# A change to a kernel

A Trainium2 kernel in raw Bass. Each change is traced through the code before it is run; then its result is given, and at the end why.

## The inputs

From the reference program:

~~~python
D_MODEL = 1024
BATCH = 1
SEQ = 512
DEPTH = 2
N_EVEN = (DEPTH + 1) // 2
N_ODD = DEPTH // 2
Q_BLOCK = 128
RMS_EPS = 1e-6
NEG_INF = -1e30
FOX_HEADS = 8
FOX_HEAD_DIM = 64
FOX_WIDTH = FOX_HEADS * FOX_HEAD_DIM
FORGET_BIAS_MEAN = 3.0
MLA_HEADS = 8
MLA_NOPE_DIM = 64
MLA_ROPE_DIM = 32
MLA_V_DIM = 64
MLA_Q_RANK = 384
MLA_KV_RANK = 256
ROPE_THETA = 10000.0
EVEN_IN_WIDTH = 3 * FOX_WIDTH + FOX_HEADS + MLA_Q_RANK + MLA_KV_RANK + MLA_ROPE_DIM
EVEN_MIX_WIDTH = FOX_WIDTH + MLA_HEADS * MLA_V_DIM
DIFF_HEADS = 8
DIFF_HEAD_DIM = 64
DIFF_V_DIM = 2 * DIFF_HEAD_DIM
ODD_IN_WIDTH = 4 * DIFF_HEADS * DIFF_HEAD_DIM + DIFF_HEADS * DIFF_V_DIM
ODD_MIX_WIDTH = DIFF_HEADS * DIFF_V_DIM
D_FF = 2816
CONV_WIDTH = 3
DEPTH_2 = 1
N_MIXERS = 2
DN_HEAD_DIM = 128
DN_HEADS = D_MODEL // DN_HEAD_DIM
DN_WIDTH = DN_HEADS * DN_HEAD_DIM
DN_CONV = 4
DN_CHUNK = 64
DN_IN = 4 * DN_WIDTH + 2 * DN_HEADS
SWA_HEAD_DIM = 64
SWA_HEADS = D_MODEL // SWA_HEAD_DIM
WINDOW = 128
def setup_inputs(seed=0):
    out = dict(first_inputs(seed))
    for name, value in second_inputs(seed + 1).items():
        if name != "x":
            out[name + "_2"] = value
    return out
def setup_inputs(seed=0):
    import zlib
    import numpy as np
    out = dict(_drawn_inputs(seed))
    spreads = {}
    factors = {'odd_lambda_k1': 2.72,
     'ffn_conv_b': 3.096,
     'norm_mix_2': 6.371,
     'norm_mlp_2': 18.443,
     'norm_final_2': 8.071,
     'dn_norm_w_2': 23.086}
    for name, (base, spread) in spreads.items():
        noise = np.random.default_rng([zlib.crc32(name.encode()), seed]).standard_normal(out[name].shape)
        drawn = base * np.exp(spread * noise) if base else spread * noise
        out[name] = jnp.asarray(drawn.astype(out[name].dtype))
    for name, factor in factors.items():
        out[name] = (out[name] * factor).astype(out[name].dtype)
    return out
~~~

## The kernel

This version passes the check below. Parts that the changes do not touch are left out, as marked.

~~~python
from contextlib import ExitStack
import numpy as np
import concourse.bass as bass
import concourse.mybir as mybir
F32 = mybir.dt.float32
F32R = mybir.dt.float32r
LOG_EXP = "natural_log_exp_and_others"
ACT = mybir.ActivationFunctionType
ALU = mybir.AluOpType
AX = mybir.AxisListType
P = 128
SEQ, DM = 512, 1024
KT = DM // P
TT = SEQ // P
H = 8
# ... lines 16 to 72 left out
    def tick(self, name, event=None, by=1):
        s = self.sem(name)
        self.count[name] += by
        if event is not None:
            assert self.open is not None or self.again or event not in self.found, event
            self.found.setdefault(event, (name, self.count[name], 0))
            if self.open is not None:
                self.open.append((event, self.count[name]))
        return s, by
    def at(self, event, i=None):
        if self.known is None:
            return self.sem("first_build"), 1
        name, value, stride = self.known[event]
        if i is None:
            return self.sem(name), value
        return self.sem(name), i * stride + value
# ... lines 89 to 99 left out
        before, self.open = dict(self.count), []
# ... lines 101 to 110 left out
def build(nc, dram, known):
    ctx = ExitStack()
    with ctx:
        ev = Events(nc, ctx, known)
        tick, at = ev.tick, ev.at
        sem = ev.sem
        place = [((nc.sbuf_base + 63) // 64) * 64]
        def sb(name, shape, dt=F32, where=None):
            size = 4 * int(np.prod(shape[1:]))
            if where is None:
                where = place[0]
                place[0] += size
            assert where + size <= nc.sbuf_usable_end, (name, where + size - nc.sbuf_usable_end)
            return nc.alloc_sbuf_tensor_at(name, shape, dt, offset=where)
# ... lines 125 to 127 left out
        hL = sb("hL", [P, KT, SEQ], F32R)
        raw = [sb(f"raw{s}", [P, SLOT]) for s in range(2)]
        wH = [sb(f"wH{s}", [P, SLOT], F32R) for s in range(2)]
        wL = [sb(f"wL{s}", [P, SLOT], F32R) for s in range(2)]
        y_at = place[0]
        y = sb("y", [P, KT, SEQ])
        const = sb("const", [P, 768])
        vec = sb("vec", [P, NVEC])
        sq_at = place[0]
        sq = sb("sq", [P, 2, SEQ])
        ss = sb("ss", [P, SEQ])
        dg = sb("dg", [P, TT, P])
        small = sb("small", [P, 64])
        stat = sb("stat", [P, 64])
        base = place[0]
        ident, ones, window = const[:, 0:P], const[:, P:2 * P], const[:, 2 * P:]
        eps = small[:, 60:61]
        rinv = dg[:].rearrange("p t n -> p (t n)")
        wide_sums = ("ffn_pre0", "ffn_pre1", "mix2", "mlp2")
        def stage(items):
            place[0] = base
            return [sb(*it) for it in items]
        xin, = stage([("xin", [P, TT, DM])])
        xout = sb("xout", [P, TT, DM], F32, base + 4 * 2 * MLP_GROUP * SEQ)
# ... lines 152 to 155 left out
        cqRaw = sb("cqRaw", [P, 5, SEQ], F32, cq_at)
        foxH, foxL = sb("foxH", [P, 4, SEQ], F32R, qF_at), sb("foxL", [P, 4, SEQ], F32R, qF_at + 4 * 4 * SEQ)
        gate_rows = sb("gate_rows", [P, SEQ], F32, qF_at + 4 * 16 * SEQ)
        rank_inverse = sb("rank_inverse", [P, 2, SEQ], F32, qF_at + 4 * 18 * SEQ)
        qM, kM = sb("qM", [P, H, SEQ], F32, h_at), sb("kM", [P, H, SEQ], F32, h_at + 4 * H * SEQ)
        mH, mL, ft = stage([("mH", [P, MLP_GROUP, SEQ], F32R), ("mL", [P, MLP_GROUP, SEQ], F32R), ("ft", [P, 8, SEQ])])
        vO, dist, probO, lamt, dH, dL, qk = stage([
            ("vO", [P, TT, DM]), ("dist", [P, SEQ]), ("probO", [P, 2, 2, 1280]), ("lamt", [P, 128]),
            ("dH", [P, H, SEQ], F32R), ("dL", [P, H, SEQ], F32R), ("qk", [P, 2, 2, SEQ])])
        qkv, S, dconst, tok, lt, dec, attnBlk, kTok = stage([
            ("qkv", [P, 24, SEQ]), ("S", [P, H, P]), ("dconst", [P, 784]), ("tok", [P, 24, 32]),
            ("lt", [P, SEQ]), ("dec", [P, SEQ]), ("attnBlk", [P, 2, 8, P]), ("kTok", [P, 2, 8, P])])
# ... lines 168 to 174 stand in the diff
        wbaH, wbaL = sb("wbaH", [P, P], F32R, kTok_at + 4 * (P + SEQ)), sb("wbaL", [P, P], F32R, kTok_at + 4 * (2 * P + SEQ))
        oH, oL = sb("oH", [P, KT, SEQ], F32R, base), sb("oL", [P, KT, SEQ], F32R, base + 4 * 16 * SEQ)
        wide_at = {"ffn0_up0": (10752, 18944), "ffn1_up0": (10752, 18944), "odd_in": (59456, 20480), "dn_qkv": (59456, 20480)}
        wide = {name: [sb(f"{name}_second{f}", [P, SLOT], F32R, base + at_) for f, at_ in enumerate(ats)] for name, ats in wide_at.items()}
        late_half = {name: [sb(f"{name}_late{f}", [P, SLOT // 2], F32R, base + at_) for f, at_ in enumerate((67648, 28672))]
                     for name in ("odd_in", "dn_qkv")}
        xT = ss
# ... lines 182 to 188 stand in the diff
        gates_raw, gates_abs, gates_log = (tok[:, m:m + 2, :].rearrange("p a b -> p (a b)").rearrange("p (k n) -> p k n", k=8)
                                       for m in (12, 14, 16))
        coef, q_floor, o_sums, o_inv = tok[:, 19, 0:8], tok[:, 20, :], tok[:, 21, :], tok[:, 22, :]
        PT = y[:].rearrange("p (a j) n -> p a j n", a=2)
        bank = [ctx.enter_context(nc.psum_tensor(f"bank{b}", [P, 512], F32)) for b in range(8)]
# ... lines 194 to 228 left out
        def part(a):
            return slice(64 * a, 64 * a + 64)
        def token_half(f):
            return slice(256 * f, 256 * f + 256)
        def chunk(n):
            return slice(64 * n, 64 * n + 64)
        def blocks(ap):
            return ap.rearrange("p (n i) -> p n i", n=8)
        def over_free(cols):
            return cols.unsqueeze(2).to_broadcast([P, 8, 64])
        def over_chunks(m):
            return m.unsqueeze(1).to_broadcast([P, 8, 64])
# ... lines 241 to 319 left out
        def _(sp):
            def load(name, n, j, s):
                w = WIDTH[name]
                sp.dma_start(raw[s][:, 0:w].unsqueeze(1),
                             dram[name].rearrange("u p c -> p u c")[:, bass.ds(j, 1), :]).then_inc(w_in[s], 16)
# ... lines 325 to 331 left out
            def features(k):
                sp.dma_start(x[:, k, :], dram["x"][:, k, :]).then_inc(*tick(f"loaded_x{k}", f"in.x{k}", 16))
            sp.dma_start(vec[:, 0:8], dram["vec"][:, 0:8]).then_inc(*tick("loaded_gain", "in.gain", 16))
# ... lines 335 to 343 left out
            sp.dma_start(raw[1][:, 0:SLOT // 2], dram["even_in"][1, :, 0:SLOT // 2]).then_inc(*tick("second_loaded", "in.second", 16))
            sp.dma_start(raw[1][:, SLOT // 2:], dram["even_in"][1, :, SLOT // 2:]).then_inc(w_in[1], 16)
            sp.dma_start(const[:], dram["const"]).then_inc(*tick("loaded_const", "in.const", 16))
            sp.dma_start(vec[:, 8:], dram["vec"][:, 8:]).then_inc(*tick("loaded_vec", "in.vec", 16))
# ... lines 348 to 371 left out
            for t in range(3):
                for half in range(2):
                    sp.wait_ge(*at(f"out.copied{t}.{half}"))
                sp.dma_start(dram["out"][t * P:(t + 1) * P, :], xout[:, t, :]).then_inc(*tick(f"stored{t}", f"out.stored{t}", 16))
# ... lines 376 to 378 left out
        def _(pe):
            mm = nc.tensor.matmul
# ... lines 381 to 500 left out
            def token_sums(tag, event, i=None):
                pe.wait_ge(*at(event, i))
                if tag in wide_sums:
                    mm(bank[6][:], ones, ss[:], start=True, stop=True).then_inc(*tick("sums_pe", f"{tag}.sum{KT - 1}"))
# ... lines 505 to 597 left out
            def pair_scores(m):
# ... lines 599 to 615 left out
                for e in range(2):
                    if g < 4:
                        q, k = qF[half(e), g, i * P:n], kF[half(e), g, 0:n]
                    else:
                        rows = slice(0, (96, P)[e])
# ... lines 621 to 623 left out
                    mm(bank[2 + e][:, 0:n], q, k, start=True, stop=True).then_inc(*tick("pair_pe", f"pair.scores{m}.{e}"))
# ... lines 625 to 645 left out
            def rank_sum(what, squares):
# ... lines 647 to 649 left out
                mm(bank[7][:], ones, squares, start=True, stop=True).then_inc(*tick("sums_pe", f"{what}.sums"))
# ... lines 651 to 845 left out
            for t, (u, tl, k) in enumerate(begin):
                diff_events(12 * 16 + t)
                if k == 0:
# ... lines 849 to 852 left out
                    else:
                        pe.wait_ge(*at(f"diff.biased{H - 1}.0.1"))
# ... lines 855 to 860 left out
            def squares_summed(what, p, out):
                pe.wait_ge(*at(f"dn.{what}sq{p}"))
                for n in range(8):
                    for e in range(2):
                        o = P * (n % 4) + 64 * e
                        last = mm(out[part(e), n:n + 1], sq[:, n // 4, o:o + 64], ones[:, 0:1], start=True, stop=True)
                last.then_inc(*tick("dn_scalar_pe", f"dn.{what}sum{p}"))
# ... lines 868 to 870 left out
            def third(tl, k):
# ... lines 872 to 875 left out
                if (tl, k) == (0, 7):
                    pe.wait_ge(*at("dn.wba"))
                    for kk in range(KT):
                        c = slice(kk * 16, kk * 16 + 16)
                        last = three(bank[7][0:16, :], (wbaH[:, c], wbaL[:, c]), (hH[:, kk, :], hL[:, kk, :]), kk == 0, kk == KT - 1)
                    last.then_inc(*tick("dn_gate_pe", "dn.ba_rows"))
                if (tl, k) == (1, 5):
                    pe.wait_ge(*at("dn.ba_scaled"))
                    for n in range(8):
                        for e in range(2):
                            last = mm(bank[6][part(e), 8 * n:8 * n + 8], rows16[0:16, chunk(n)], pick16[:, 8 * e:8 * e + 8],
                                      start=True, stop=True)
                    last.then_inc(*tick("dn_gate_pe", "dn.ba"))
                    squares_summed("k", 0, bank[7][:, 0:8])
# ... lines 890 to 904 left out
            def gates(t):
                if t == 4:
                    pe.wait_ge(*at("dn.gates"))
                    mm(bank[6][:, 64:96], prefix, tok[:, 17, :], start=True, stop=True)
                    mm(bank[6][:, 96:128], chunk_mask, tok[:, 17, :], start=True, stop=True)
                    for e in range(2):
# ... lines 911 to 923 stand in the diff
                        last = mm(bank[b][part(e), chunk(n)], key(p, e, n), (key, query)[kind](p, e, n), start=True, stop=True)
                last.then_inc(*tick("dn_prep_pe", event))
            def small(b, left, right, event):
                for n in range(8):
                    for e in range(2):
                        last = mm(bank[b][part(e), chunk(n)], left[part(e), chunk(n)], right[part(e), chunk(n)], start=True, stop=True)
                last.then_inc(*tick("dn_prep_pe", event))
            def to_tokens(p, f, kind, event):
                for n in range(4):
                    last = nc.tensor.transpose(bank[4][:, n * P:(n + 1) * P], (value if kind else keys)(p, 4 * f + n), ident)
                last.then_inc(*tick("dn_prep_pe", event))
            def prep(p, t):
                if t == 0:
                    if p == 0:
                        pe.wait_ge(evac, t0 + 6)
# ... lines 939 to 952 stand in the diff
                    pe.wait_ge(*at(f"dn.din{p}"))
                    pe.wait_ge(*at(f"dn.silu{6 * p + 3}"))
                    grams(p, 2, 1, f"dn.qk{p}")
                for rnd in range(1, 6):
                    if t == 4 + 4 * rnd:
                        pe.wait_ge(*at(f"dn.x{p}.{rnd - 1}"))
                        if rnd == 1:
                            squares_summed("q", p, bank[4][:, 0:8])
                            pe.wait_ge(*at(f"dn.attn{p}"))
                        small(2, lt, xT, f"dn.lx{p}.{rnd}")
                    if t == 6 + 4 * rnd:
                        pe.wait_ge(*at(f"dn.t{p}.{rnd}"))
                        small(3, dec, yT, f"dn.xx{p}.{rnd}")
# ... lines 966 to 971 left out
                if t == 18:
                    pe.wait_ge(*at(f"dn.kt{p}.1"))
                    pe.wait_ge(*at(f"dn.silu{6 * p + 5}"))
# ... lines 975 to 978 left out
            def scan_read(p, n):
                for e in range(2):
# ... lines 981 to 983 left out
                    mm(bank[5 + e][:, P * e:P * e + P], key_query(p, e, n), S[:, 2 * p + e, :], start=True, stop=True)\
                        .then_inc(*tick("scan_pe", f"scan.ws{p}.{n}.{e}"))
            def scan_solve(p, n):
# ... lines 987 to 991 left out
                mm(bank[5][:, 2 * P:3 * P], yBlk[:, p % 2, n, :], R, start=True, stop=True).then_inc(*tick("scan_pe", f"scan.v{p}.{n}"))
            def scan_write(p, n):
# ... lines 994 to 1001 left out
                mm(bank[6][:, 0:P], attnBlk[:, p % 2, n, :], vNew[:], start=True, stop=True).then_inc(*tick("scan_pe", f"scan.at{p}.{n}"))
# ... lines 1003 to 1096 left out
        def _(act):
            def a(out, in_, func, **kw):
                return nc.scalar.activation(out, in_, func, **kw)
# ... lines 1100 to 1125 left out
            def inverse_root(dst, src, n, log, event):
                a(dst, src, ACT.Ln, bias=eps, scale=1.0 / n).then_inc(*tick("norm_act", log))
# ... lines 1128 to 1314 left out
            act.wait_ge(*at("in.eps"))
# ... lines 1316 to 1319 left out
            act.dma_start(rope[:], dram["rope"]).then_inc(*tick("loaded_rope", "in.rope", 16))
            def gate_bias(g):
# ... lines 1322 to 1325 left out
                act.dma_start(cB[:, g % 2, :, :], dram["gate_rows"][2 * g:2 * g + 2, :].unsqueeze(0).to_broadcast([P, 2, SEQ]))\
                    .then_inc(*tick(f"gate_loaded{g}", f"gate.bias{g}", 16))
            act.wait_ge(*at("gate.min"))
            gate_log = prob[0:H, 0, 0:512]
            a(gate_log, misc[0:H, :], ACT.Abs, bias=v("b_forget")[0:H, :]).then_inc(*tick("gate_act", "gate.abs"))
# ... lines 1331 to 1333 left out
            a(gate_log, gate_log, ACT.Ln, bias=1.0).then_inc(*tick("gate_act", "gate.ln"))
            act.wait_ge(*at("gate.rows"))
            act.dma_start(dram["gate_rows"], gate_rows[0:H, :]).then_inc(*tick("gate_stored", "gate.stored", 16))
# ... lines 1337 to 1362 left out
            for t in range(34, 240):
# ... lines 1364 to 1370 left out
                if 146 <= t < 162 and t % 2 == 0:
# ... lines 1372 to 1374 left out
                    if l == 0:
                        act.wait_ge(*at("rope.key"))
                        for e in range(2):
                            rows = slice(64 * (1 - e), 64 * (1 - e) + 32)
# ... lines 1379 to 1406 left out
                if t == 188:
                    act.wait_ge(*at("rope.sin1"))
                    a(small[:, 8:9], eps, ACT.Copy).then_inc(evac, TILES["even_ukv"] + TILES["even_uq"])
# ... lines 1410 to 1445 left out
            act.dma_start(dist[:], dram["dist"]).then_inc(*tick("loaded_dist", "in.dist", 16))
# ... lines 1447 to 1465 left out
            def diff_root(p):
                act.wait_ge(*at(f"diff.mean{2 * p + 1}"))
                a(small[:, 16:24], small[:, 8:16], ACT.Ln, bias=eps, scale=1.0 / P).then_inc(*tick("diff_act", f"diff.log{p}"))
# ... lines 1469 to 1499 left out
            act.dma_start(wba[:], dram["wba"]).then_inc(*tick("loaded_wba", "in.wba", 16))
            act.dma_start(dconst[:], dram["dconst"]).then_inc(*tick("loaded_dconst", "in.dconst", 16))
# ... lines 1502 to 1505 left out
            a(identD[:], ident, ACT.Copy)
            a(maskD[:], dconst[:, 256:320], ACT.Copy).then_inc(*tick("dn_gate_act", "dn.masks"))
            def tap3(l):
                evacuated("dn_qkv", l)
                if l >= 2:
                    act.wait_ge(*at(f"dn.silu{l - 2}"))
                a(y[:, l % 2, :], y[:, 2 + l % 2, :], ACT.Copy, scale=conv_col(3, l)).then_inc(*tick("dn_conv_act", f"dn.tap3.{l}"))
            def silu(l):
                act.wait_ge(*at(f"dn.tap0.{l}"))
                a(home(l), blocks(y[:, l % 2, :]), ACT.Silu).then_inc(*tick("dn_conv_act", f"dn.silu{l}"))
# ... lines 1516 to 1518 left out
            def squares_of(what, p, kind, *clear):
                act.wait_ge(*at(f"dn.silu{6 * p + 2 * kind + 1}"))
                for event in clear:
                    act.wait_ge(*at(event))
                a(sq[:].rearrange("p a (n e i) -> p (a n) e i", n=4, e=2), quarters(p)[:, :, 1:3] if kind == 0 else quarters(p)[:, :, 0:4:3],
# ... lines 1524 to 1530 stand in the diff
                for e in range(2):
                    last = a(key_size[part(1 - e), 8 * p:8 * p + 8], lnss[part(e), p, :], ACT.Exp, scale=0.5)
                last.then_inc(*tick("dn_scalar_act", f"dn.size{p}"))
                a(expo[:, p, 1, :], expo[:, p, 1, :], ACT.Exp).then_inc(*tick("dn_scalar_act", f"dn.expo{p}"))
# ... lines 1535 to 1540 stand in the diff
                act.wait_ge(*at("dn.expabs"))
                a(gates_abs, gates_abs, ACT.Ln, bias=1.0).then_inc(*tick("dn_gate_act", "dn.ln"))
            def gates(t):
                if t == 5:
                    act.wait_ge(*at("dn.base"))
                    for e in range(2):
                        last = a(gl[:, e::2, :], bank[6][:, 256 + 32 * e:288 + 32 * e].rearrange("p (q n) -> p q n", q=4), ACT.Exp)
                    last.then_inc(*tick("dn_gate_act", "dn.totals"))
                    a(tok[:, 2, :], tok[:, 1, :], ACT.Exp).then_inc(*tick("dn_gate_act", "dn.egc"))
# ... lines 1550 to 1556 stand in the diff
                else:
                    act.wait_ge(*at(f"dn.din{p - 1}"))
                for e in range(2):
# ... lines 1560 to 1568 stand in the diff
                        act.wait_ge(*at(f"dn.k{p}.{f}"))
                        a(kTok[:, p % 2, 4 * f:4 * f + 4, :], bank[4][:].rearrange("p (n d) -> p n d", n=4), ACT.Copy)\
                            .then_inc(*tick("dn_prep_act", f"dn.kt{p}.{f}"))
            def scan(p, n):
                if n == 0:
                    act.wait_ge(*at(f"dn.expo{p}"))
                act.wait_ge(*at(f"scan.v{p}.{n}"))
                for e in range(2):
                    last = a(vBlk[part(e), e, :], bank[5][part(e), 2 * P:3 * P], ACT.Copy, scale=expo[part(e), p, 1, n:n + 1])
                last.then_inc(*tick("scan_act", f"scan.vd{p}.{n}"))
                a(vNew[:], bank[5][:, 2 * P:3 * P], ACT.Copy).then_inc(*tick("scan_act", f"scan.vn{p}.{n}"))
            def scan_read(p, n):
                act.wait_ge(*at(f"scan.ws{p}.{n}.1"))
                for e in range(2):
                    rows = part(e)
                    a(output(p, n)[rows, :], bank[5 + e][rows, P * e:P * e + P], ACT.Copy, scale=tok[rows, 2, 8 * p + n:8 * p + n + 1])\
# ... lines 1585 to 1591 stand in the diff
                a(o_half(oH, p, f), z_half(p, f), ACT.Copy).then_inc(*tick("dn_back_act", f"dn.hi{p}.{f}"))
            hi_early("dn_qkv", 3)
            for l in (0, 1):
                tap3(l)
            for l in (0, 1):
                silu(l)
            squares_of("k", 0, 0)
            for l in (2, 3):
                tap3(l)
            silu(2)
            softplus()
            key_norm(0)
            tap3(4)
            silu(3)
            for t in range(208 + len(out_begin)):
                for p, n in scans_at(t, 0):
                    scan_read(p, n)
# ... lines 1609 to 1615 stand in the diff
                        gate_rows_in(p)
                for p in range(4):
                    prep(p, t - prep_slot(p))
                for l in range(4, 24):
                    if t == conv_slot(l) + 1 and l > 4:
                        tap3(l)
                    if t == conv_slot(l) + (8 if l > 4 else 14):
                        silu(l)
                for l in range(8):
# ... lines 1625 to 1635 stand in the diff
                for cols, _, slot, (p, f) in roots:
                    if t == slot:
                        act.wait_ge(*at(f"dn.var{p}.{f}"))
                        nc.scalar.preload_act_table_set(LOG_EXP)
                        a(o_inv[:, cols], o_inv[:, cols], ACT.Ln, scale=1.0 / P).then_inc(*tick("dn_scalar_act", f"dn.log{p}.{f}"))
# ... lines 1641 to 1708 left out
            act.dma_start(dram["out"][3 * P:4 * P, :], xout[:, 3, :]).then_inc(*tick("stored3", "out.stored3", 16))
        @block.vector
        def _(dve):
            tt, ts, stt = nc.vector.tensor_tensor, nc.vector.tensor_scalar, nc.vector.scalar_tensor_tensor
            def chain(ins, name, event, i=None):
                ins.then_inc(*tick(name, event))
                dve.wait_ge(*at(event, i))
# ... lines 1716 to 1768 left out
            def half_summed(name, f):
# ... lines 1770 to 1772 left out
                tt(ss[:, cols], ss[:, cols], sq[:, 0, cols], ALU.add).then_inc(*tick("tail_sums_dve", f"{name}.ss6.{f}"))
            def post_pre(prev, down, post, tag, name):
# ... lines 1775 to 1779 left out
                def added(k, cols, event):
                    dve.wait_ge(*at(f"{post}.t{event}"))
                    tt(x[:, k, cols], x[:, k, cols], y[:, k, cols], ALU.add).then_inc(*tick("norm_dve", f"{post}.x{event}"))
# ... lines 1783 to 1837 left out
            def tile_out(name, i, a_, mode, t0=0):
# ... lines 1839 to 1841 left out
                if mode != "y":
                    done(name, i * 4 + a_)
                    dst = (x if mode[0] == "x" else y)[:, bass.ds(i * 4 + (a_ + t0), 1), :]
                    tt(dst, dst, bank[a_][:].unsqueeze(1), ALU.add).then_inc(evac, 1)
# ... lines 1846 to 1849 left out
                tt(ss[:], ss[:], sq[:, a_ % 2, :], ALU.add).then_inc(*tick("sums_dve", f"{tag}.ss"))
# ... lines 1851 to 1855 left out
            def normed_out(name, down, following):
# ... lines 1857 to 1862 left out
                for l in range(6):
                    if down:
                        lo_of(l + 1, cols=WIDTH[name])
                        done(name, l)
                        tt(y[:, l, :], y[:, l, :], bank[l % 4][:], ALU.add).then_inc(evac, 1)
# ... lines 1868 to 1871 left out
                    if l:
# ... lines 1873 to 1875 left out
                        tt(ss[:], sq[:, 0, :] if l == 1 else ss[:], sq[:, l % 2, :], ALU.add).then_inc(*tick("sums_dve", f"{name}.ss{l}"))
# ... lines 1877 to 1904 left out
            nc.vector.memset(eps, EPS).then_inc(*tick("norm_dve", "in.eps"))
# ... lines 1906 to 1989 left out
            def rotated(g):
                dve.wait_ge(*at(f"rope.sin{g}"))
                tt(sq[:, g, :], sq[:, g, :], ss[:], ALU.add).then_inc(*tick("rope_dve", f"rope.rotated{g}"))
# ... lines 1993 to 2002 left out
            ts(gate_rows[0:H, :], gate_log, -1.0, None, ALU.mult).then_inc(*tick("gate_dve", "gate.rows"))
            for t in range(34, 240):
# ... lines 2005 to 2013 left out
                if t == 57:
# ... lines 2015 to 2017 left out
                    tt(misc[64:96, :], misc[64:96, :], sq[64:96, 1, :], ALU.add).then_inc(*tick("rope_dve", "rope.key"))
                if t in (91, 100):
                    k = 1 if t == 91 else 2
                    dve.wait_ge(*at(f"cq.sq{k}"))
                    tt(sq[:, 0, :], sq[:, 0, :], sq[:, 1, :], ALU.add).then_inc(*tick("norm_dve", "cq.added" if k == 1 else "cq.squares"))
                if t == 115:
                    dve.wait_ge(*at("cq.sq4"))
                    tt(ss[:], ss[:], sq[:, 1, :], ALU.add).then_inc(*tick("norm_dve", "ckv.squares"))
# ... lines 2026 to 2090 left out
            ts(lamt[:, 68:69], lamt[:, 68:69], -LAMBDA_INIT, None, ALU.add).then_inc(*tick("lam_dve", "lam.minus"))
            ts(lamt[:, 70:71], v("subln"), 1.0 - LAMBDA_INIT, None, ALU.mult).then_inc(*tick("lam_dve", "lam.gain"))
            dve.wait_ge(*at("mix_pre1.tokens"))
            def odd_evict(l):
# ... lines 2095 to 2097 left out
                if u % 3 == 2:
                    c = 256 * (u // 3)
                    tt(vO[:, 2 * tl:2 * tl + 2, c:c + 256], b[:].rearrange("p (t n) -> p t n", t=2),
                       stat[:, 56 + 2 * tl:58 + 2 * tl].unsqueeze(2).to_broadcast([P, 2, 256]), ALU.mult).then_inc(evac, 1)
# ... lines 2102 to 2186 left out
            tt(wbaL[:], wba[:], wbaH[:].bitcast(F32), ALU.subtract).then_inc(*tick("dn_gate_dve", "dn.wba"))
# ... lines 2188 to 2193 left out
            def taps(ls):
                for tap in (2, 1, 0):
                    for l in ls:
                        d = 3 - tap
                        dve.wait_ge(*at(f"dn.tap{tap + 1}.{l}"))
                        stt(y[:, l % 2, d:], y[:, 2 + l % 2, 0:SEQ - d], conv_col(tap, l), y[:, l % 2, d:],
                            ALU.mult, ALU.add).then_inc(*tick("dn_conv_dve", f"dn.tap{tap}.{l}"))
            def evicted_z(l):
                done("dn_z", l)
                if l in (4, 5):
                    dve.wait_ge(*at(f"dn.silu{18 + l}"))
                tt(z_tile(l), bank[l % 2][:], rinv, ALU.mult).then_inc(evac, 1)
            def tap(l, n):
                d = 3 - n
                dve.wait_ge(*at(f"dn.tap{n + 1}.{l}"))
                stt(y[:, l % 2, d:], y[:, 2 + l % 2, 0:SEQ - d], conv_col(n, l), y[:, l % 2, d:],
                    ALU.mult, ALU.add).then_inc(*tick("dn_conv_dve", f"dn.tap{n}.{l}"))
            def gate_inputs():
                dve.wait_ge(*at("dn.ba"))
                by8 = bank[6][:, 0:64].rearrange("p (n k) -> p k n", k=8)
                tt(gates_raw, by8, v("dt_bias", 0, 8).unsqueeze(2).to_broadcast([P, 8, 8]), ALU.add)\
                    .then_inc(*tick("dn_gate_dve", "dn.z"))
            def gate_logs():
                dve.wait_ge(*at("dn.z"))
                dve.wait_ge(*at("dn.ln"))
                chain(stt(gates_raw, gates_raw, 0.0, gates_abs, ALU.max, ALU.add), "dn_gate_dve", "dn.softplus")
                stt(gates_log, gates_raw, -1.0, coef.unsqueeze(2).to_broadcast([P, 8, 8]), ALU.mult, ALU.mult)\
                    .then_inc(*tick("dn_gate_dve", "dn.gates"))
            def gates(t):
                if t == 4:
                    dve.wait_ge(*at("dn.gates"))
                    dve.wait_ge(*at("dn.gc"))
                    chain(nc.vector.tensor_copy(tok[:, 1, :], bank[6][:, 64:96]), "dn_gate_dve", "dn.gc_copied")
                    quad = [tok[:, m, :].rearrange("p (q n) -> p q n", q=4) for m in (16, 1)]
                    chain(tt(base_k[:, :, 0, :], quad[1], quad[0], ALU.subtract), "dn_gate_dve", "dn.begun")
                    tt(base_k[:, :, 1, :], bank[6][:, 96:128].rearrange("p (q n) -> p q n", q=4), base_k[:, :, 0, :], ALU.subtract)\
                        .then_inc(*tick("dn_gate_dve", "dn.base"))
                    key_base(0)
                if t == 6:
                    dve.wait_ge(*at("dn.egc"))
# ... lines 2234 to 2242 stand in the diff
                tt(shift[:, p, :], lnss[:, p, :], base_k[:, p, 0, :], ALU.add).then_inc(*tick("dn_scalar_dve", f"dn.shift{p}"))
# ... lines 2244 to 2258 stand in the diff
                if t == 4:
                    dve.wait_ge(*at(f"dn.qk{p}"))
                    for e in range(2):
                        last = tt(attnBlk[part(e), p % 2, :, part(e)], blocks(bank[2][part(e), :]), blocks(dec[part(e), :]), ALU.mult)
                    last.then_inc(*tick("dn_prep_dve", f"dn.attn{p}"))
                if t == 8:
                    dve.wait_ge(*at(f"dn.qsum{p}"))
                    ts(q_floor[:, 8 * p:8 * p + 8], bank[4][:, 0:8], EPS, EPS * P * P, ALU.add, ALU.mult)\
                        .then_inc(*tick("dn_prep_dve", f"dn.qs{p}"))
                for rnd in range(1, 6):
                    if t == 4 + 4 * rnd:
                        dve.wait_ge(*at(f"dn.lx{p}.{rnd}"))
                        tt(blocks(dec[:]), blocks(bank[2][:]), over_chunks(merges[rnd - 1]), ALU.mult)\
                            .then_inc(*tick("dn_prep_dve", f"dn.t{p}.{rnd}"))
                    if t == 6 + 4 * rnd:
                        dve.wait_ge(*at(f"dn.xx{p}.{rnd}"))
                        dve.wait_ge(*at(f"dn.y{p}.{rnd - 1}"))
                        if rnd < 5:
                            chain(tt(yp, yp, bank[3][:], ALU.subtract), "dn_prep_dve", f"dn.y{p}.{rnd}")
                            nc.vector.transpose(xT[:], yp).then_inc(*tick("dn_prep_dve", f"dn.x{p}.{rnd}"))
                        else:
                            for e in range(2):
                                last = tt(yBlk[part(1 - e), p % 2, :, part(e)], blocks(yp[part(e), :]), blocks(bank[3][part(e), :]), ALU.subtract)
                            last.then_inc(*tick("dn_prep_dve", f"dn.y{p}.{rnd}"))
                for f in range(2):
                    if t == 19 + 4 * f:
                        dve.wait_ge(*at(f"dn.v{p}.{f}"))
                        dve.wait_ge(*at(f"dn.size{p}"))
                        b4 = key_size[:, 8 * p + 4 * f:8 * p + 4 * f + 4].unsqueeze(2).to_broadcast([P, 4, P])
                        tt(four_values(p, f), bank[4][:].rearrange("p (n d) -> p n d", n=4), b4,
                           ALU.mult).then_inc(*tick("dn_prep_dve", f"dn.bv{p}.{f}"))
            def scan_right(p, n):
# ... lines 2291 to 2293 left out
                for e in range(2):
                    dve.wait_ge(*at(f"scan.ws{p}.{n}.{e}"))
                    rows = part(1 - e)
                    last = stt(R[rows, :], bank[5 + e][rows, P * e:P * e + P], minus_egc[rows, p, n:n + 1], value(p, n)[rows, :], ALU.mult, ALU.add)
                last.then_inc(*tick("scan_dve", f"scan.r{p}.{n}"))
            def scan_state(p, n):
# ... lines 2300 to 2309 left out
                tt(output(p, n), output(p, n), bank[6][:, 0:P], ALU.add).then_inc(*tick("scan_dve", f"scan.o{p}.{n}"))
            def o_summed(p, f):
                dve.wait_ge(*at(f"dn.osq{p}.{f}"))
                o = 8 * p + 4 * f
                nc.vector.tensor_reduce(o_sums[:, o:o + 4], sq[:, f, :].rearrange("p (n d) -> p n d", n=4), AX.X, ALU.add)\
                    .then_inc(*tick("dn_scalar_dve", f"dn.os{p}.{f}"))
# ... lines 2316 to 2340 left out
            tt(rows16[:], bank[7][0:16, :], rinv[0:16, :], ALU.mult).then_inc(*tick("dn_gate_dve", "dn.ba_scaled"))
# ... lines 2342 to 2349 left out
            for t in range(208 + len(out_begin)):
# ... lines 2351 to 2358 left out
                    if t == conv_slot(l) and l > 4:
                        evicted(l)
                    if t - conv_slot(l) in ((2, 4, 6) if l > 4 else (10, 11, 12)):
                        tap(l, {2: 2, 4: 1, 6: 0, 10: 2, 11: 1, 12: 0}[t - conv_slot(l)])
                for l in range(8):
# ... lines 2364 to 2370 stand in the diff
                for cols, slot, _, (p, f) in roots:
                    if t == slot:
                        for q in range(cols.start // 8, (cols.stop + 7) // 8):
                            dve.wait_ge(*at(f"dn.qs{q}"))
                        dve.wait_ge(*at(f"dn.os{p}.{f}"))
                        tt(o_inv[:, cols], o_sums[:, cols], q_floor[:, cols], ALU.add).then_inc(*tick("dn_scalar_dve", f"dn.var{p}.{f}"))
# ... lines 2377 to 2434 left out
            for l in range(4, 6):
                lo_early("mlp_down2", l - 3)
                done("mlp_down2", l - 4)
                tt(x[:, l, :], x[:, l, :], bank[l - 4][:], ALU.add).then_inc(evac, 1)
                dve.wait_ge(*at(f"mlp_down2.sq{l}"))
                dve.wait_ge(*at("mlp_down1.tile3.ss" if l == 4 else "mlp_down2.ss4"))
                tt(ss[:], ss[:], sq[:, l % 2, :], ALU.add).then_inc(*tick("sums_dve", f"mlp_down2.ss{l}"))
# ... lines 2442 to 2455 left out
        def _(pool):
            def masked(m):
# ... lines 2458 to 2460 left out
                else:
                    pool.wait_ge(*at(f"gate.bias{g}"))
# ... lines 2463 to 2490 left out
def constants():
# ... lines 2492 to 2496 left out
    chunk = (i // 64) == (j // 64)
# ... lines 2498 to 2515 left out
def kernel(**inputs):
# ... lines 2517 to 2581 left out
    def program(known):
        nc = bacc.Bacc("TRN2", target_bir_lowering=False, num_devices=1, dynamic_dma_scratch_size=8192)
        dram = {n: nc.dram_tensor(f"in_{n}", t.shape, F32, kind="ExternalInput").ap() for n, t in arrays.items()}
        dram["gate_rows"] = nc.dram_tensor("gate_rows", (H, SEQ), F32, kind="Internal").ap()
        dram["gc_rows"] = nc.dram_tensor("gc_rows", (32, P), F32, kind="Internal").ap()
        dram["out"] = nc.dram_tensor("out", (SEQ, DM), F32, kind="ExternalOutput").ap()
# ... lines 2588 to 2592 left out
~~~

## The check

Each version is built for the chip and then run in the instruction-level simulator with its race detector on. The run must end, and the outputs must be finite and agree with the reference within bounds. A version can fail by a data race, a semaphore race, a deadlock, NaN or inf, wrong values, a read of memory that it has not written, or a refusal by the build. The simulator fills memory that was never written with NaN and refuses most reads of bytes that still belong to an earlier tile.

## Change 1, to the kernel above

~~~diff
--- before.py
+++ after.py
@@ -168,7 +168,7 @@
         vNew, vBlk = sb("vNew", [P, P]), sb("vBlk", [P, 2, P])
         yBlk = sb("yBlk", [P, 2, 8, P], F32, y_at + 4 * 4 * SEQ)
         yT, R = window, vec[:, VEC["conv0"]:VEC["conv0"] + P]
-        rowsG, gl, gcB = sb("rowsG", [64, P]), sb("gl", [P, H, 8]), sb("gcB", [P, SEQ])
+        rowsG, gl, gcB = sb("rowsG", [32, P]), sb("gl", [P, H, 8]), sb("gcB", [P, SEQ])
         identD, maskD = sb("identD", [P, P], F32R), sb("maskD", [P, 64], F32R)
         kTok_at = base + 4 * (24 * SEQ + H * P + 784 + 24 * 32 + 6 * SEQ)
         wba, rows16 = sb("wba", [P, P], F32, kTok_at), sb("rows16", [16, SEQ], F32, kTok_at + 4 * P)
@@ -182,7 +182,7 @@
         prefix, chunk_mask, firsts, eye, pick16 = (dconst[:, 0:P], dconst[:, P:2 * P], dconst[:, 320:384], dconst[:, 704:768],
                                                    dconst[0:16, 768:784])
         merges = [dconst[:, 384 + 64 * m:448 + 64 * m] for m in range(5)]
-        key_size, gc_egc, tot = tok[:, 0, :], tok[:, 1:3, :].rearrange("p a b -> p (a b)"), tok[:, 3, :]
+        key_size, tot = tok[:, 0, :], tok[:, 3, :]
         base_k, expo = (tok[:, 4 + 3 * m:7 + 3 * m, :].rearrange("p a b -> p (a b)").rearrange("p (q k n) -> p q k n", q=4, k=3)
                         for m in range(2))
         shift, minus_egc, lnss = (tok[:, m, :].rearrange("p (q n) -> p q n", q=4) for m in (10, 11, 18))
@@ -911,13 +911,14 @@
                         last = mm(bank[6][:, 256 + 32 * e:288 + 32 * e], chunk_mask[:, 64 * e:64 * e + 1].to_broadcast([P, P]),
                                   tok[:, 17, :], start=True, stop=True)
                     last.then_inc(*tick("dn_gate_pe", "dn.gc"))
-                if t == 10:
-                    pe.wait_ge(*at("dn.egc"))
-                    nc.tensor.transpose(bank[6][0:64, P:2 * P], gc_egc, ident).then_inc(*tick("dn_gate_pe", "dn.rows_turned"))
+                if t == 7:
+                    pe.wait_ge(*at("dn.gc_copied"))
+                    nc.tensor.transpose(bank[6][0:32, P:2 * P], tok[:, 1, :], ident).then_inc(*tick("dn_gate_pe", "dn.rows_turned"))
             def key_scalars(p, t):
-                if p and t == 36:
+                if p and t == 38:
                     pe.wait_ge(*at(f"dn.bv{p - 1}.1"))
-                    squares_summed("k", p, bank[4][:, 0:8])
+                    pe.wait_ge(*at(f"dn.silu{6 * p + 1}"))
+                    grams(p, 4, 0, f"dn.kk{p}")
             def grams(p, b, kind, event):
                 for n in range(8):
                     for e in range(2):
@@ -939,14 +940,13 @@
                         pe.wait_ge(*at("dn.rows"))
                         for n in range(8):
                             for e in range(2):
-                                mm(bank[2][part(e), chunk(n)], ident[0:64, n:n + 1].to_broadcast([64, 64]), rowsG[0:64, part(e)],
+                                mm(bank[2][part(e), chunk(n)], ident[0:32, n:n + 1].to_broadcast([32, 64]), rowsG[:, part(e)],
                                    start=n == 0, stop=False, skip_group_check=True)
                         last = mm(blocks(bank[2][:]), identD[:], over_chunks(maskD[:]), start=False, stop=True, skip_group_check=True)
                         last.then_inc(*tick("dn_prep_pe", "dn.spread0"))
+                        grams(p, 3, 0, f"dn.kk{p}")
                     else:
                         pe.wait_ge(*at(f"dn.y{p - 1}.5"))
-                    grams(p, 3, 0, f"dn.kk{p}")
-                    if p:
                         pe.wait_ge(*at(f"dn.silu{6 * p + 3}"))
                         grams(p, 2, 1, f"dn.qk{p}")
                 if t == 4 and p == 0:
@@ -1524,7 +1524,7 @@
                   ACT.Square).then_inc(*tick("dn_sq_act", f"dn.{what}sq{p}"))
             def key_norm(p):
                 act.wait_ge(*at(f"dn.ksum{p}"))
-                a(lnss[:, p, :], bank[4][:, 0:8] if p else bank[7][:, 0:8], ACT.Ln, bias=eps)\
+                a(lnss[:, p, :], lnss[:, p, :] if p else bank[7][:, 0:8], ACT.Ln, bias=eps)\
                     .then_inc(*tick("dn_scalar_act", f"dn.lnss{p}"))
             def key_exponents(p):
                 act.wait_ge(*at(f"dn.exponents{p}"))
@@ -1535,6 +1535,7 @@
             def softplus():
                 act.wait_ge(*at("dn.z"))
                 a(gates_abs, gates_raw, ACT.Abs).then_inc(*tick("dn_gate_act", "dn.abs"))
+                nc.scalar.preload_act_table_set(LOG_EXP)
                 a(coef, v("a_log", 0, 8), ACT.Exp)
                 act.wait_ge(*at("dn.abs"))
                 a(gates_abs, gates_abs, ACT.Exp, scale=-1.0).then_inc(*tick("dn_gate_act", "dn.expabs"))
@@ -1550,7 +1551,7 @@
                     key_exponents(0)
             def gate_rows_out():
                 act.wait_ge(*at("dn.rows"))
-                act.dma_start(dram["gc_rows"], rowsG[0:32, :]).then_inc(*tick("dn_rows_stored", "dn.rows_stored", 16))
+                act.dma_start(dram["gc_rows"], rowsG[:]).then_inc(*tick("dn_rows_stored", "dn.rows_stored", 16))
             def gate_rows_in(p):
                 if p == 1:
                     act.wait_ge(*at("dn.rows_stored"))
@@ -1560,9 +1561,10 @@
                     act.dma_start(blocks(gcB[part(e), :]), dram["gc_rows"][8 * p:8 * p + 8, part(e)].unsqueeze(0).to_broadcast([64, 8, 64]))\
                         .then_inc(*tick(f"dn_rows_loaded{p}", f"dn.rows_in{p}" if e else None, 16))
             def prep(p, t):
-                if t == 1:
+                if t == (-5 if p else 1):
                     act.wait_ge(*at(f"dn.din{p}"))
                     a(dec[:], dec[:], ACT.Exp).then_inc(*tick("dn_prep_act", f"dn.dec{p}"))
+                if t == 1:
                     squares_of("q", p, 1, f"dn.ksum{p}", *([f"dn.os{p - 2}.1"] if p >= 2 else []))
                 for f in range(2):
                     if t == 11 + 4 * f:
@@ -1585,7 +1587,7 @@
                         .then_inc(*tick("scan_act", f"scan.read{p}.{n}.{e}"))
             def o_squared(p, f):
                 act.wait_ge(*at(f"scan.o{p}.{4 * f + 3}"))
-                act.wait_ge(*at(f"dn.os2.{f}" if p == 3 else f"dn.qsum{p + 1}" if f == 0 else f"dn.ksum{p + 2}" if p < 2 else "dn.qsum3"))
+                act.wait_ge(*at(f"dn.os2.{f}" if p == 3 else f"dn.qsum{p + 1}"))
                 a(sq[:, f, :].rearrange("p (n d) -> p n d", n=4), outputs(p, f), ACT.Square).then_inc(*tick("dn_sq_act", f"dn.osq{p}.{f}"))
             def head_hi(p, f):
                 act.wait_ge(*at(f"dn.gated{p}.{f}"))
@@ -1609,7 +1611,7 @@
                 for p, n in scans_at(t, 1):
                     scan(p, n)
                 gates(t)
-                if t == 13:
+                if t == 10:
                     gate_rows_out()
                 for p in range(1, 4):
                     if t == prep_slot(p - 1) + 8:
@@ -1625,11 +1627,10 @@
                     if t == 154 + 8 * l:
                         silu_z(l)
                 for p in range(1, 4):
-                    if t == 48 * p - 14:
-                        squares_of("k", p, 0, f"dn.qsum{p - 1}", *([f"dn.os{p - 2}.0"] if p >= 2 else []))
-                    if t == 48 * p - 11:
+                    if t == 48 * p - 8:
+                        nc.scalar.preload_act_table_set(LOG_EXP)
                         key_norm(p)
-                    if t == 48 * p - 9:
+                    if t == 48 * p - 6:
                         key_exponents(p)
                 for p, f in halves_at(t, squared_at):
                     o_squared(p, f)
@@ -2234,9 +2235,16 @@
                     for e in range(2):
                         last = ts(tok[part(1 - e), 11, :], tok[part(e), 2, :], -1.0, None, ALU.mult)
                     last.then_inc(*tick("dn_gate_dve", "dn.minus"))
-                if t == 7:
+                if t == 8:
                     dve.wait_ge(*at("dn.rows_turned"))
-                    nc.vector.tensor_copy(rowsG[:], bank[6][0:64, P:2 * P]).then_inc(*tick("dn_gate_dve", "dn.rows"))
+                    nc.vector.tensor_copy(rowsG[:], bank[6][0:32, P:2 * P]).then_inc(*tick("dn_gate_dve", "dn.rows"))
+            def key_sums(p):
+                dve.wait_ge(*at(f"dn.kk{p}"))
+                dve.wait_ge(*at(f"dn.qsum{p - 1}"))
+                if p >= 2:
+                    dve.wait_ge(*at(f"dn.os{p - 2}.0"))
+                chain(tt(blocks(sq[:, 0, :]), blocks(bank[4][:]), over_chunks(eye), ALU.mult), "dn_scalar_dve", f"dn.diag{p}")
+                nc.vector.tensor_reduce(lnss[:, p, :], blocks(sq[:, 0, :]), AX.X, ALU.add).then_inc(*tick("dn_scalar_dve", f"dn.ksum{p}"))
             def key_base(p):
                 dve.wait_ge(*at(f"dn.lnss{p}"))
                 dve.wait_ge(*at("dn.base"))
@@ -2244,15 +2252,15 @@
                 tt(expo[:, p, 1, :], base_k[:, p, 1, :], lnss[:, p, :], ALU.subtract).then_inc(*tick("dn_scalar_dve", f"dn.exponents{p}"))
             def prep(p, t):
                 yp = yT
-                if t == 0:
+                if t == (-6 if p else 0):
                     dve.wait_ge(*at(f"dn.masked{p}" if p else "dn.spread0"))
                     dve.wait_ge(*at(f"dn.shift{p}"))
                     tt(blocks(dec[:]), blocks(gcB[:] if p else bank[2][:]), over_free(shift[:, p, :]), ALU.subtract)\
                         .then_inc(*tick("dn_prep_dve", f"dn.din{p}"))
-                if t == 2:
+                if t == (1 if p else 2):
                     dve.wait_ge(*at(f"dn.kk{p}"))
                     dve.wait_ge(*at(f"dn.dec{p}"))
-                    chain(tt(lt[:], bank[3][:], dec[:], ALU.mult), "dn_prep_dve", f"dn.lt{p}")
+                    chain(tt(lt[:], bank[4 if p else 3][:], dec[:], ALU.mult), "dn_prep_dve", f"dn.lt{p}")
                     chain(tt(blocks(yp), blocks(lt[:]), over_chunks(firsts), ALU.mult), "dn_prep_dve", f"dn.first{p}")
                     chain(tt(blocks(yp), over_chunks(eye), blocks(yp), ALU.subtract), "dn_prep_dve", f"dn.y{p}.0")
                     nc.vector.transpose(xT[:], yp).then_inc(*tick("dn_prep_dve", f"dn.x{p}.0"))
@@ -2364,7 +2372,9 @@
                     if t == 152 + 8 * l:
                         evicted_z(l)
                 for p in range(1, 4):
-                    if t == 48 * p - 11:
+                    if t == 48 * p - 9:
+                        key_sums(p)
+                    if t == 48 * p - 7:
                         key_base(p)
                 for p, f in halves_at(t - 1, squared_at):
                     o_summed(p, f)
~~~

### Trace

1. The diff, in order.
- `rowsG` shrinks to 32 rows and `gc_egc` goes.
- The PE transpose moves from t 10 to t 7, takes only `tok[:, 1, :]`, and waits `dn.gc_copied` instead of `dn.egc`; it writes `bank[6][0:32, P:2 * P]`.
- `key_scalars` replaces sums of squares by `grams` into bank 4.
- The spread contracts 32 rows. `grams` into bank 3 remains for p 0 only.
- For p 1 to 3 `key_norm` works in place on `lnss`. `softplus` and `key_norm` gain table preloads.
- `gate_rows_out` moves to t 10. The exponential of `dec` moves to t -5.
- `o_squared` loses its `ksum` wait.
- ACT key slots become 48p-8 and 48p-6.
- DVE `rows` moves to t 8, `key_sums` is new, `din` moves to -6, `lt` to 1 with bank 4, and `key_base` to 48p-7.

2. Shapes of the rows. `tok[:, 1, :]` is [128, 32], so its transpose is [32, 128], matching `bank[6][0:32, P:2 * P]`, `rowsG` and `dram["gc_rows"]` (32, 128). For p 0 the spread selects row n with `ident[0:32, n:n + 1]`, n 0 to 7, against `rowsG[:, part(e)]`, a 32 by 64 operand. Rows 32 to 63 held the exp values, and no printed reader uses them. This closes.

3. Is the norm the same number? `grams(p, 4, 0, ...)` writes key times key into `bank[4][part(e), chunk(n)]`. The DVE multiplies by `eye` and reduces the 64 columns of each block, giving one value per token partition and n: [128, 8] in `lnss[:, p, :]`. `squares_summed` filled the same `out[part(e), n:n + 1]`. ACT waits `dn.ksum{p}`, now raised by the reduce, before the in-place Ln. The reduce writes these bytes before their first read.

4. Does bank 4 survive until `lt`? PE waits `dn.bv{p - 1}.1`, the last printed reader of the previous tokens, before the grams. The next printed write, `squares_summed("q", p, bank[4][:, 0:8])`, comes after `dn.x{p}.0`, which follows `lt` on the DVE. The bank holds the gram for both `key_sums` and `lt`. Closed by the `dn.x{p}.0` wait.

5. Is `sq[:, 0, :]` free for the diagonal? `key_sums` waits `dn.qsum{p - 1}`, and for p 2 and 3 `dn.os{p - 2}.0`. The later q squares wait `dn.ksum{p}`. For p 0 to 2, `o_squared(p, 0)` waits `dn.qsum{p + 1}`, which follows `ksum{p + 1}`; for p 3 it waits `dn.os2.0`. For half 1 the removed `ksum{p + 2}` protected squares that touched both halves; the diagonal touches half 0 only, and q squares of p + 2 wait `dn.os{p}.1`. No uncovered overlap.

6. Can the early `dec` write hit a reader? The last reader of the previous `dec` is `small(3, dec, yT, ...)` of round 5, and the DVE waits `dn.xx{p - 1}.5` before its last subtraction. `din` at t -6 comes after that on the same queue if `prep_slot(p)` is about 48p, whose definition is left out. With slot 48p the orders are DVE: sums 48p-9, base 48p-7, din 48p-6; ACT: norm 48p-8, exponents 48p-6, exp 48p-5. For p 1 that is 39, 41, 42 and 40, 42, 43; for p 3 it is 135, 137, 138 and 136, 138, 139. Each wait points to an earlier slot, so no cycle appears.

7. Preloads. They select the set used by the following Exp and Ln; a later Silu needs its own load, and the Trainium skill on ScalarE activation tables says the back end places a load before every activation that needs one. No operand changes.

8. Bank 6 around the moved transpose. PE at t 4 writes columns 64:128 and 256:320, raising `dn.gc`. The DVE then runs:
`chain(nc.vector.tensor_copy(tok[:, 1, :], bank[6][:, 64:96]), "dn_gate_dve", "dn.gc_copied")`
then the subtraction `dn.begun`, then a read of `bank[6][:, 96:128]` raising `dn.base`. ACT waits `dn.base` and reads `bank[6][:, 256 + 32 * e:288 + 32 * e]` twice, raising `dn.totals`, then `dn.egc`.

9. What ordered the old transpose? `dn.egc` follows both ACT reads on ACT's strict FIFO, and those follow `dn.base`. So when PE passed that wait, every DVE and ACT read of bank 6 was over.

10. What orders the new one? `pe.wait_ge(*at("dn.gc_copied"))` is met after the first of four bank 6 reads. Still ahead are the DVE read of 96:128 and ACT's two reads of 256:320, all over 128 partitions. The transpose writes columns 128:256 of partitions 0:32, so quadrant 0 of the same bank is shared. Bytes are disjoint. The PSUM page of the Trainium skill says a TensorE write and a VectorE or ScalarE read of one bank and quadrant collide even at disjoint columns, and asks for semaphore guards by bank.

11. Could another PE wait between t 4 and t 7 supply the order? The printed PE `gates` has none, and printed `prep` for p 0 waits `dn.rows`, which comes after this transpose. The DVE waits `dn.egc` at t 6, but PE takes nothing printed from it before t 7. The tile boundary and its evac waits are in lines left out; the slots are not printed. A few matmul groups sit between, which is time and not order. ACT may be late there, having Silu work before and an Exp table to load.

12. Does this code treat banks as guarded? The totals need only `dn.gc` by data, yet ACT waits `dn.base`, which keeps its bank 6 reads after the DVE's. The `dn.egc` wait gave PE the same protection, and it left with the exp rows.

13. Weighing. Norm, scratch, `dec` and slot changes close. The open place is the transpose into bank 6, with DVE and ACT reads of that bank unordered against it. It occurs before any of the p 1 to 3 changes. A hidden evac wait or a detector that looks at bytes or overlap in time only could let it through. The forecast is a PSUM bank conflict between the transpose and the `dn.base` or `dn.totals` reads.

Verdict before the run: it fails with a data race (chance of passing: 36 in 100).

### Result

The version failed with a data race.

~~~text
PsumBankConflict: PSUM bank conflict (core 0): DVE READ(bank6) and the earlier PE WRITE(bank6) both use PSUM bank 6, partitions 0-31, and nothing orders them: the earlier instruction is PE instruction #6162 and engine DVE is only synchronized with PE instructions through #6152.
Prior Instruction I-6657 :  PE Matmult wait:S[dn_gate_dve]>=6 out=[dt.float32@bank6_set+128:[[512, 32], [1, 128]]] in=[dt.float32@const_59_set:[[768, 128], [1, 128]], dt.float32@tok_98_set+32:[[768, 128], [1, 32]]] start_tensor_calc=True stop_tensor_calc=True is_transpose=True tile_size=(128, 32) tile_position=(0, 0)  update:S[dn_gate_pe]++1
Current Instruction I-15570 : DVE TensorTensor wait:S[dn_gate_dve]>=7 out=[dt.float32@tok_98_set+136:[[768, 128], [24, 4], [1, 8]]] in=[dt.float32@bank6_set+96:[[512, 128], [1, 32]], dt.float32@tok_98_set+128:[[768, 128], [24, 4], [1, 8]]] op=AluOpType.subtract  update:S[dn_gate_dve]++1
~~~

## Trying a fix

Step 10 found it: I-6657, the transpose, waits only for `dn_gate_dve` at 6, `dn.gc_copied`; I-15570 is the DVE read of `bank[6][:, 96:128]`. The repair must also cover ACT's totals reads. `dn.totals` follows `dn.base`, so one PE wait orders all four.

~~~diff
--- before.py
+++ after.py
@@ -913,5 +913,5 @@
                     last.then_inc(*tick("dn_gate_pe", "dn.gc"))
                 if t == 7:
-                    pe.wait_ge(*at("dn.gc_copied"))
+                    pe.wait_ge(*at("dn.totals"))
                     nc.tensor.transpose(bank[6][0:32, P:2 * P], tok[:, 1, :], ident).then_inc(*tick("dn_gate_pe", "dn.rows_turned"))
             def key_scalars(p, t):
~~~

The wait at t 7 points to ACT work of t 5, which needs DVE and PE work of t 4, so no cycle appears. It also implies `dn.gc_copied`, and the later `dn.egc` increment follows on the ACT queue. The remaining risk is a second fault hidden behind this early one: left-out lines define `prep_slot` and the calls of `key_scalars`, on which bank 4 and the early `dec` depend. The printed orders there close, so a pass is more likely than not. Chance of passing: 77 in 100.

The patched version passed the check.

The run confirms that waiting `dn.totals` leaves no fault the check finds, later changes included; the patched version was not run on a chip. This cures the fault: the transpose follows the DVE read and both ACT reads of bank 6. It stays at t 7 and does not wait for the `dn.egc` exponential, as the version before the change did. A wait on `dn.base` alone was not tried, so the ACT pair was never tested alone.

## Why change 1 failed

The deciding rule is in the message and in the Trainium skill's PSUM page: accesses by two engines to one bank and quadrant need ordering, whatever the columns. Before the change the `dn.egc` wait gave it, since ACT raises that event after its bank 6 reads, and those wait for `dn.base`, which the DVE raises with its own last read. That page measures a TensorE write against a VectorE read as an error with wrong data, so an overlap would harm a chip; not run there.

The trace in hindsight. Step 10 decided it. Steps 8, 9 and 12 recount correctly, and so do the slots 39, 41, 42 and 40, 42, 43 in step 6. Step 11 rested on left-out evac waits; for the DVE read the message settles that doubt, since no order existed. Its remark that ACT may be late there is untested: `silu(3)` is printed before the loop, but the message says nothing of ACT. Step 1 is too broad about `dec` and `lt`: the moves to t -6, -5 and 1, and the use of bank 4, hold for p 1 to 3 only, while p 0 keeps t 0, 1 and 2 and bank 3. The ACT reads of 256:320 against the transpose are likely a second pair, not named by the message; the patched version orders them too.

To carry over. When a PSUM write is moved earlier and its wait is swapped for one that covers only its data input, list every other engine's pending read or write of that bank and quadrant, and check that the waits that remain order each of them against the moved write, even at disjoint columns.
